# A change to a kernel

A Trainium2 kernel in Tile. Each change is traced through the code before it is run; then its result is given, and at the end why.

## The inputs

From the reference program:

~~~python
D_MODEL = 1024
BATCH = 1
SEQ = 512
DEPTH = 1
ATTN_HEADS = D_MODEL // 256
ATTN_HEAD_DIM = 64
ATTN_V_DIM = 2 * ATTN_HEAD_DIM
ATTN_QK_WIDTH = ATTN_HEADS * 2 * ATTN_HEAD_DIM
ATTN_V_WIDTH = ATTN_HEADS * ATTN_V_DIM
Q_BLOCK = 128
NEG_INF = -1e30
REL_BUCKETS = 32
REL_MAX_DISTANCE = 128
SSM_GROUP_CH = 16
SSM_WIDTH = D_MODEL // 2
SSM_GROUPS = SSM_WIDTH // SSM_GROUP_CH
SSM_STATE = 64
SSM_DT_MIN = 1e-3
SSM_DT_MAX = 1e-1
SSM_EIG_MAX_RE = -1e-4
N_BRANCHES = 2
SPLIT_Q = ATTN_QK_WIDTH
SPLIT_K = SPLIT_Q + ATTN_QK_WIDTH
SPLIT_V = SPLIT_K + ATTN_V_WIDTH
SPLIT_U = SPLIT_V + SSM_WIDTH
IN_WIDTH = SPLIT_U + N_BRANCHES * D_MODEL
MOE_GROUPS = 4
MOE_EXPERTS_PER_GROUP = 8
MOE_EXPERTS = MOE_GROUPS * MOE_EXPERTS_PER_GROUP
MOE_TOP_K = 2
MOE_D_FF = D_MODEL // 2
MOE_BLOCK = 256
NORM_EPS = 1e-6
SUBLN_EPS = 1e-5
kernel_name = 'hybrid_diffattn_s5_hiermoe_block'
~~~

## The kernel

This version passes the check below. Parts that the changes do not touch are left out, as marked.

~~~python
import math
from contextlib import ExitStack
import concourse.bass as bass
import concourse.tile as tile
from concourse import mybir
from concourse._compat import with_exitstack
F32 = mybir.dt.float32
F32R = mybir.dt.float32r
BF16 = mybir.dt.bfloat16
I32 = mybir.dt.int32
AF = mybir.ActivationFunctionType
OP = mybir.AluOpType
AX = mybir.AxisListType
PSUM = bass.MemoryType.PSUM
DRAM = bass.MemoryType.DRAM
T, D = 512, 1024
KC = D // 128
NT = T // 128
NE = 32
CAP = 64
H = 4
NST = 16
MAGIC = 12582912.0
TWO_PI = 2.0 * math.pi
# ... lines 25 to 28 left out
LAMBDA_INIT = 0.8 - 0.6 * math.exp(-0.3 * 0)
SUBLN_EPS = 1e-5
LN2_HI = 0.693359375
LN2_LO = math.log(2.0) - LN2_HI
NWS = 4
NWH = 4
RING = 17
FA, FB = 3, 3
GIVE = [(), (), (0, ), (1, ), (2, 3), (4, ), (5, ), (6, 7)]
COL = {"c": 0, "bada": 8, "g1": 24, "subg": 32, "lre": 33, "lim": 49, "ls": 65, "dsk": 81, "ident": 85, "sel": 213}
NCOL = 217
CST = {"iota": 0, "ustr": 512, "tri": 640, "tri4": 704, "i64": 720, "tok": 784}
NCST = 792
def _ap(t, off, pat):
    a = t[:] if not isinstance(t, bass.AP) else t
    return bass.AP(tensor=a.tensor, offset=a.offset + off, ap=pat)
@with_exitstack
def hybrid_block(ctx: ExitStack, tc: tile.TileContext, x, cols, cst, ada_a, ada_b, b_rows, bc_rows, lamv, relb,
                 onehot, units, rw, rb, bpad, cpad, w_ein, w_eout, out, dbg=None):
    nc = tc.nc
    V, S, G, TE = nc.vector, nc.scalar, nc.gpsimd, nc.tensor
    dbg = dbg or {}
    def dump(name, t):
        if name in dbg:
            nc.sync.dma_start(dbg[name], t)
    per = ctx.enter_context(tc.tile_pool(name="per", bufs=1))
    psum = ctx.enter_context(tc.tile_pool(name="psum", bufs=1, space=PSUM))
    dram = ctx.enter_context(tc.tile_pool(name="dram", bufs=1, space=DRAM))
    def bank(i, shape=(128, 512), name=None):
        return psum.tile(list(shape), F32, tag=f"b{i}", name=name or f"bank{i}")
    p1 = ExitStack()
    late = p1.enter_context(tc.tile_pool(name="late", bufs=1))
    early = p1.enter_context(tc.tile_pool(name="early", bufs=1))
    mid = p1.enter_context(tc.tile_pool(name="mid", bufs=1))
    def t1(tag, shape, dt=F32, name=None):
        pool = late if tag[:-1] == "tmp" else mid if tag[:-1] in ("BT", "CT", "sgA", "xs") else early
        return pool.tile(list(shape), dt, tag=tag, name=name or tag)
    def tt(o, a, b, op, eng=None):
        return (eng or V).tensor_tensor(o, a, b, op=op)
    def ts(o, a, s1, op0, s2=None, op1=None, eng=None):
        (eng or V).tensor_scalar(o, a, s1, s2, op0=op0, **({"op1": op1} if op1 is not None else {}))
    def stt(o, a, s, b, op0, op1, **k):
        V.scalar_tensor_tensor(o, a, s, b, op0=op0, op1=op1, **k)
    def f32(a):
        return a.bitcast(F32)
    colt = per.tile([128, NCOL], F32, name="colt")
    nc.sync.dma_start(colt, cols)
    xs = [per.tile([128, D], F32, name=f"X{i}", tag=f"X{i}") for i in range(NT)]
    for i in range(NT):
        nc.sync.dma_start(xs[i], x[i * 128:(i + 1) * 128, :])
    cstt = per.tile([128, NCST], F32, name="cstt")
    ident = colt[:, COL["ident"]:COL["ident"] + 128]
    iota = cstt[:, 0:512]
    i64 = cstt[:, CST["i64"]:CST["i64"] + 64]
    def col(name, n=1, off=0):
        return colt[:, COL[name] + off:COL[name] + off + n]
    def const(name, v, dt=F32, shape=(128, 1)):
        t = per.tile(list(shape), dt, name=name)
        V.memset(t, v)
        return t
    eps6 = const("eps6", 1e-6)
    halfpi = const("halfpi", math.pi / 2)
    NU = 52
    wu, wst, gate1 = {}, {}, []
    def load(u):
        if u not in wst:
            wst[u] = late.tile([128, 1024], F32, tag="WS", bufs=NWS, name=f"ws{u}")
            nc.sync.dma_start(wst[u], units[u])
    def unit(u):
# ... lines 98 to 104 left out
        hi = mid.tile([128, 1024], F32R, tag="WH", bufs=NWH, name=f"wh{u}")
        lo = mid.tile([128, 1024], F32R, tag="WL", bufs=NWH, name=f"wl{u}")
# ... lines 107 to 110 left out
    def ahead(u):
        for v in range(u, min(u + 2, NU)):
            unit(v)
    def blk(b, n=1):
        if b % 8 == 0:
            ahead(b // 8)
        hi, lo = unit(b // 8)[(b % 8) // 4]
        o = 128 * (b % 4)
        return hi[:, o:o + 128 * n], lo[:, o:o + 128 * n]
    def mm3(o, w, xx, start, stop, w_first=True):
        wh, wl = w
        xh, xl = xx
        prs = ((wh, xh), (wh, xl), (wl, xh))
        for i, (a, b) in enumerate(prs):
            if not w_first:
                a, b = b, a
            TE.matmul(o, a, b, start=start and i == 0, stop=stop and i == 2)
    def mm3x(o, st, mv, start, stop):
        (sh, sl), (mh, ml) = st, mv
        for i, (a, b) in enumerate(((sh, mh), (sh, ml), (sl, mh))):
            TE.matmul(o, a, b, start=start and i == 0, stop=stop and i == 2)
    cact = early.tile([128, KC], F32, name="cact")
    S.activation(cact, col("c", 8), AF.Silu)
    c32 = early.tile([128, KC, 32], F32, name="c32")
    V.tensor_copy(c32, cact[:, :, None].to_broadcast([128, KC, 32]))
    def sl(t, i):
        return t[:, i]
    def pair(shape=(128, 2, 512), name="pair"):
        return psum.tile(list(shape), F32, tag="b23", name=name)
    def two(i, name):
        if i == 0:
            return [bank(0, name=name), bank(1, name=name)]
        t = pair(name=name)
        return [t[:, 0], t[:, 1]]
    prm = early.tile([128, 32, NST], F32, name="prm")
    names = ("lr", "st", "mag", "ang", "k", "r", "ar", "sn", "cs", "are", "aim", "fh", "fl", "f2h", "f2l", "den", "nr",
             "cor", "coi", "t0", "t1", "mag2", "a2r", "a2i", "er", "ei", "nei")
    P_ = {n: prm[:, i] for i, n in enumerate(names)}
    lre, lim, lst = col("lre", NST), col("lim", NST), col("ls", NST)
    ki = early.tile([128, NST], I32, name="ki")
    def exp_(o, v, k, r):
        ts(r, v, -87.0, OP.max, 88.0, OP.min)
        ts(k, r, 1.0 / math.log(2.0), OP.mult, MAGIC, OP.add)
        ts(k, k, -MAGIC, OP.add)
        stt(r, k, -LN2_HI, r, OP.mult, OP.add)
        stt(r, k, -LN2_LO, r, OP.mult, OP.add)
        ts(o, r, 1.0 / 5040, OP.mult)
        for f in (720, 120, 24, 6, 2, 1):
            stt(o, o, 1.0 / f, r, OP.add, OP.mult)
        ts(ki, k, 127.0, OP.add)
        ts(ki, ki, 23, OP.logical_shift_left)
        stt(o, o, 1.0, ki.bitcast(F32), OP.add, OP.mult)
    def params_a():
        p = P_
        ts(p["lr"], lre, -1e-4, OP.min)
        exp_(p["st"], lst, p["k"], p["t1"])
        tt(p["t0"], p["lr"], p["st"], OP.mult)
        exp_(p["mag"], p["t0"], p["k"], p["t1"])
        tt(p["ang"], lim, p["st"], OP.mult)
# ... lines 170 to 172 left out
        for _ in range(2):
# ... lines 174 to 212 left out
    def w32(a):
        return a[:, :, None].to_broadcast([128, NST, 32])
    def v32(a):
        return a.rearrange("p (t h) -> p t h", h=32)
    def rsqrt(o, v, tmp):
        ts(o.bitcast(I32), v.bitcast(I32), -0.5, OP.mult, 1597463007.0, OP.add)
        for _ in range(3):
            stt(tmp, o, -0.5, v, OP.mult, OP.mult)
            tt(tmp, tmp, o, OP.mult)
            stt(o, tmp, 1.5, o, OP.add, OP.mult)
    st4 = per.tile([128, 4, NT], F32, name="st4")
# ... lines 224 to 226 left out
        S.activation(scr, xs[i], AF.Square, accum_out=st4[:, 0, i:i + 1])
# ... lines 228 to 234 left out
    tx = [late.tile([128, 512], F32, tag="mag", bufs=2, name="tx") for i in range(2)]
    BT = [t1(f"BT{i}", [128, 2, 4, 128], name=f"BT{i}") for i in range(2)]
    CT = [t1(f"CT{i}", [128, 2, NST, 32], name=f"CT{i}") for i in range(2)]
    G0 = early.tile([128, 4, 32], F32, name="G0")
    def cmul(o_re, o_im, a_re, a_im, b_re, b_im, tmp):
        tt(o_re, a_re, b_re, OP.mult)
        tt(tmp, a_im, b_im, OP.mult)
        tt(o_re, o_re, tmp, OP.subtract)
        tt(o_im, a_re, b_im, OP.mult)
        tt(tmp, a_im, b_re, OP.mult)
        tt(o_im, o_im, tmp, OP.add)
    def load_bc():
        nc.sync.dma_start(bp, bpad)
        nc.sync.dma_start(CT[0].rearrange("p r t h -> p r (t h)"), cpad)
    def setup_b():
        cmul(v32(bb[0]), v32(bb[1]), w32(P_["cor"]), w32(P_["coi"]), v32(bp[:, 0]), v32(bp[:, 1]), v32(tx[0]))
        cmul(v32(abb[0]), v32(abb[1]), w32(P_["are"]), w32(P_["aim"]), v32(bb[0]), v32(bb[1]), v32(tx[0]))
    def setup_t():
        for i, e in enumerate((bb, abb)):
            for ri in range(2):
                ps = bank(6, name="bt")
                for c in range(4):
                    TE.transpose(ps[:, c * 128:(c + 1) * 128], e[ri][:, c * 128:(c + 1) * 128], ident)
                S.copy(BT[i][:, ri].rearrange("p c s -> p (c s)"), ps)
# ... lines 259 to 263 left out
        ps = bank(6, (128, 4, 32), name="g0")
# ... lines 265 to 272 left out
    def bT(a, c):
        return a[:, 4 * c:4 * c + 4][:, :, None].to_broadcast([128, 4, 128])
# ... lines 275 to 287 left out
        S.activation(sinT[c], ph, AF.Sin, scale=6.283185)
        stt(kk, ph, -1.0, ph, OP.mult, OP.max)
        S.activation(cosT[c], kk, AF.Sin, bias=halfpi, scale=-TWO_PI)
# ... lines 291 to 293 left out
    hh, hl = (per.tile([128, KC, T], F32R, tag=a, name=a) for a in ("hh", "hl"))
    def hT(k):
        return hh[:, k], hl[:, k]
    ADA_TAGS = [["sgA0", "sgA1", "xs0", "xs1"], [("k0", "k1"), ("k2", "k3"), ("v0", "v1"), ("v2", "v3")],
# ... lines 298 to 323 left out
    gsc = early.tile([128, 4, 2, 2], F32, name="gsc")
    def mod_quarter(cc):
# ... lines 326 to 332 left out
        row = early.tile([128, 128], F32, tag="mrow", name="mrow")
# ... lines 334 to 341 left out
    def xpose_x(k):
        xTp[k] = bank(7, name="xT")
        for i in range(NT):
            TE.transpose(xTp[k][:, i * 128:(i + 1) * 128], xs[i][:, k * 128:(k + 1) * 128], ident)
    def make_h(k):
        g = gsc[:, k // 2, 0, k % 2:k % 2 + 1]
        s_ = gsc[:, k // 2, 1, k % 2:k % 2 + 1]
        hf = late.tile([128, T], F32, tag="hf", bufs=2, name="hf")
        S.activation(hT(k)[0], xTp[k], AF.Identity, scale=g, bias=s_)
        S.activation(hf, xTp[k], AF.Identity, scale=g, bias=s_)
        tt(hT(k)[1], hf, f32(hT(k)[0]), OP.subtract)
    acc = two(0, "acc0") + two(1, "acc2") + [bank(m, name=f"acc{m}") for m in (4, 5)]
    def group0(k):
        for m in range(6):
            mm3(acc[m], blk(6 * k + m), hT(k), k == 0, k == KC - 1)
# ... lines 357 to 379 left out
    def q_evac(h, ps):
        qT[h] = t1(f"q{h}", [128, T])
        S.activation(qT[h], ps, AF.Copy, scale=0.125)
# ... lines 383 to 387 left out
    def abank(name="acc"):
        flip[0] ^= 1
        return bank(flip[0], name=name)
    def in_chunk(b0):
        ps = abank()
        for k in range(KC):
            mm3(ps, blk(b0 + k), hT(k), k == 0, k == KC - 1)
            tick()
        return ps
    def do_qk(m):
        ps = in_chunk(48 + 8 * m)
        if m < 2:
            q_evac(2 + m, ps)
        else:
            kT[m - 2] = t1(f"k{m - 2}", [128, T], name=f"kT{m - 2}")
            S.copy(kT[m - 2], ps)
    def do_v():
        ps = [bank(b, name="vps") for b in (0, 1, 5, 6)]
        for k in range(KC):
            xh, xl = hT(k)
            vw = blk(96 + 4 * k, 4)
            for i in range(NT):
                tk = slice(i * 128, (i + 1) * 128)
                mm3x(ps[i], (xh[:, tk], xl[:, tk]), vw, k == 0, k == KC - 1)
                tick()
        for i in range(NT):
            vt[i] = t1(f"v{i}", [128, T], name=f"vt{i}")
            S.copy(vt[i], ps[i])
    SGS = ["BT0", "BT1", "CT0", "CT1"]
    SGA = ["sgA0", "sgA1", "xs0", "xs1"]
    thA, thS = [None] * 4, [None] * 4
    def gate_steps(br, m):
        lst_, tg = ((thA, SGA[m // 2]), (thS, SGS[m // 2]))[br]
        ps = abank()
        for k in range(KC):
            mm3(ps, blk(128 + 64 * br + 8 * m + k), hT(k), k == 0, k == KC - 1)
            yield
        if m % 2 == 0:
            lst_[m // 2] = t1(tg, [128, 2, T], name=f"th{br}{m}")
        S.activation(lst_[m // 2][:, m % 2], ps, AF.Tanh, scale=0.5)
    ygh, ygl = [None] * 4, [None] * 4
    def sh4(a, jj):
        return a[:, 2 * jj:2 * jj + 2, None].to_broadcast([128, 2, 2, 128])
# ... lines 431 to 442 left out
        cs, sn = sh4(cosT[c], jj), sh4(sinT[c], jj)
# ... lines 444 to 450 left out
    def ssm_mag(c):
        mg = late.tile([128, 4, 128], F32, tag="mag", bufs=2, name="mag")
        V.tensor_copy(mg, bT(P_["mag2"], c))
        V.memset(mg[:, :, 0:1], 0.0)
        return mg
    def ssm_scan(c, zz, mg, a):
# ... lines 457 to 460 left out
        if a:
            it = early.tile([128, 4, 4], F32, tag="inj", bufs=2, name="inj")
# ... lines 463 to 469 left out
    def ssm_back(c, zz, x_, jj):
        m12 = t1("tmp0", [128, 2, 2, 2, 128], name="m12")
        m34 = t1("tmp1", [128, 2, 2, 2, 128], name="m34")
        cs, sn = sh4(cosT[c], jj), sh4(sinT[c], jj)
        r4, i4 = (z[:, :, 2 * jj:2 * jj + 2].rearrange("p a j b -> p j a b") for z in zz)
        tt(m12[:, 0], r4, cs, OP.mult)
        tt(m12[:, 1], i4, sn, OP.mult)
        tt(m34[:, 0], i4, cs, OP.mult)
        tt(m34[:, 1], r4, sn, OP.mult)
        for o, m, op in ((x_[0], m12, OP.subtract), (x_[1], m34, OP.add)):
            tt(o[:, 2 * jj:2 * jj + 2, 1:257].rearrange("p j (a b) -> p j a b", a=2), m[:, 0], m[:, 1], op)
    def ssm_states():
        x_ = [t1(f"xs{i}", [128, 4, 257], name="xri"[0:1] + "ri"[i]) for i in range(2)]
        for t in x_:
            V.memset(t[:, :, 0:1], 0.0)
        return x_
    def ssm_y(c, x_):
# ... lines 487 to 499 left out
        f = late.tile([128, T], F32, tag="hf", bufs=2, name="yf")
# ... lines 501 to 508 left out
    def ztiles(c):
        o = 2 * (c % 2)
        return [per.tile([128, 2, 4, 128], F32, tag=f"X{o + i}", name=f"z{i}") for i in range(2)]
# ... lines 512 to 547 left out
    mrd = dram.tile([4, D], F32, name="mrd")
    mvb = {}
    AD_TAGS = ["sgA0", "sgA1", "AD0"]
    def ada_unit(i):
# ... lines 552 to 556 left out
        for j in range(4):
            TE.matmul(mvb[r][32 * j:32 * j + 32], c32[:, k], st[:, 256 * j:256 * j + 256], start=k == 0, stop=k == KC - 1,
                      skip_group_check=True)
        if k == 7:
            mr = early.tile([128, 256], F32, tag="mr", name="mr")
            nc.sync.dma_start(mr, _ap(b_rows, r * D, [[256, 4], [0, 32], [1, 256]]))
            tt(mr, mvb[r], mr, OP.add)
            nc.sync.dma_start(mrd[r:r + 1].rearrange("o (j n) -> (o j) n", j=4), mr[0:128:32])
    oht = late.tile([33, 640], F32, tag="WS", bufs=NWS, name="oht")
    rbt = early.tile([33, H], F32, name="rbt")
    nc.sync.dma_start(oht, onehot)
    nc.sync.dma_start(rbt, relb)
    lamt = early.tile([128, 4, 64], F32, name="lamt")
    nc.sync.dma_start(lamt, _ap(lamv, 0, [[0, 128], [64, 4], [1, 64]]))
    tv = late.tile([4, 640], F32, tag="WS", bufs=NWS, name="tv")
    for j in range(2):
        ps = bank(5 + j, (4, 320), "tvp")
        TE.matmul(ps, rbt, oht[:, 320 * j:320 * j + 320], start=True, stop=True)
        S.copy(tv[:, 320 * j:320 * j + 320], ps)
    tvd = dram.tile([4, 640], F32, name="tvd")
    nc.sync.dma_start(tvd, tv)
    bsd = dram.tile([H, 128, T], F32, name="bsd")
    nc.sync.dma_start(bsd, _ap(tvd, 127, [[640, H], [-1, 128], [1, T]]))
    Bt = {}
    def bias_load(h):
        Bt[h] = t1(f"sin{h}", [128, T], name=f"B{h}")
        nc.sync.dma_start(Bt[h], bsd[h])
    lmt = per.tile([128, 8], F32, name="lmt")
# ... lines 585 to 587 left out
    S.activation(lmt[:, 2:4], lmt[:, 0:2], AF.Exp)
    stt(lmt[:, 4:5], lmt[:, 2:3], LAMBDA_INIT, lmt[:, 3:4], OP.add, OP.subtract)
    nlam = lmt[:, 5:6]
    ts(nlam, lmt[:, 4:5], -1.0, OP.mult)
    g08 = lmt[:, 6:7]
    ts(g08, col("subg"), 1.0 - LAMBDA_INIT, OP.mult)
    NSTEP, NSSM, NADA = 112, 30, 84
    steps = ssm_steps()
    done = [0]
    def tick():
        n = done[0]
        done[0] += 1
        if n >= NSTEP:
            return
        if (n + 1) * NSSM // NSTEP > n * NSSM // NSTEP:
            next(steps, None)
        if n < NADA and (n + 1) * 32 // NADA > n * 32 // NADA:
            ada_unit(n * 32 // NADA)
    for m in range(6):
# ... lines 607 to 609 left out
        for _ in gate_steps(0, m):
# ... lines 611 to 613 left out
    def attn_scores(h, qb):
        if qb == 0:
            r0s[h] = early.tile([128, 5 * NT], F32, tag="r0", bufs=2, name="r0")
        n = 128 * (qb + 1)
        pp = pps[h, qb] = per.tile([128, 2, T], F32, tag=f"X{qb}", name="pp")
        sm = early.tile([128, 8], F32, tag="sm", bufs=4, name="sm")
        ps = two(1, "sc")
        for m in range(2):
            r = slice(64 * m, 64 * m + 64)
            TE.matmul(ps[m][:, :n], qT[h][r, 128 * qb:128 * qb + 128], kT[h][r, :n], start=True, stop=True)
        for m in range(2):
            V.tensor_tensor_reduce(pp[:, m, :n], ps[m][:, :n], Bt[h][:, T - n:], 1.0, -3e38, OP.add, OP.max, sm[:, m:m + 1])
        ts(sm[:, 2:4], sm[:, 0:2], -1.0, OP.mult)
        for m in range(2):
            S.activation(pp[:, m, :n], pp[:, m, :n], AF.Exp, bias=sm[:, 2 + m:3 + m], accum_out=sm[:, 4 + m:5 + m])
        V.reciprocal(sm[:, 6:8], sm[:, 4:6])
        stt(sm[:, 7:8], sm[:, 4:5], sm[:, 7:8], nlam, OP.mult, OP.mult)
        stt(pp[:, 0, :n], pp[:, 1, :n], sm[:, 7:8], pp[:, 0, :n], OP.mult, OP.add)
        sms[h, qb] = sm
    def attn_turn(h, qb):
        tp = bank(7, (128, 4, 128), "wtp")
        for kb in range(qb + 1):
            TE.transpose(tp[:, kb], pps[h, qb][:, 0, 128 * kb:128 * kb + 128], ident)
        wTs[h, qb] = t1(f"tmp{qb % 2}", [128, NT, 128], name="wT")
        S.copy(wTs[h, qb][:, :qb + 1], tp[:, :qb + 1])
    def attn_values(h, qb):
        if qb == 0:
            pvs[h] = bank(4 + h % 2, (128, NT, 128), "pv")
            ofs[h] = late.tile([128, NT, 128], F32, tag="mag", bufs=2, name="of")
        r0 = r0s[h]
        for kb in range(qb + 1):
            TE.matmul(pvs[h][:, qb], wTs[h, qb][:, kb], vt[kb][:, 128 * h:128 * h + 128], start=kb == 0, stop=kb == qb)
        S.activation(ofs[h][:, qb], pvs[h][:, qb], AF.Copy, scale=sms[h, qb][:, 6:7])
        V.tensor_tensor_reduce(scr2, ofs[h][:, qb], ofs[h][:, qb], 1.0, 0.0, OP.mult, OP.add, r0[:, 4 + qb:5 + qb])
    def attn_norm(h):
        r0 = r0s[h]
        ts(r0[:, 4:8], r0[:, 4:8], 1.0 / 128, OP.mult, SUBLN_EPS, OP.add)
        rsqrt(r0[:, 8:12], r0[:, 4:8], r0[:, 12:16])
        for qb in range(NT):
            ts(ofs[h][:, qb], ofs[h][:, qb], r0[:, 8 + qb:9 + qb], OP.mult)
    def attn_out(h):
        tp = bank(6, (128, NT, 128), "otp")
        for qb in range(NT):
            TE.transpose(tp[:, qb], ofs[h][:, qb], ident)
        f = late.tile([128, T], F32, tag="hf", bufs=2, name="of")
        yah[h] = t1(f"q{h}", [128, T], F32R, name=f"yah{h}")
        yal[h] = t1(f"k{h}", [128, T], F32R, name=f"yal{h}")
        tpf = tp.rearrange("p a b -> p (a b)")
        S.activation(yah[h], tpf, AF.Copy, scale=g08)
        ts(f, tpf, g08, OP.mult)
        dump(f"o{h}", f)
        tt(yal[h], f, f32(yah[h]), OP.subtract)
    ysh, ysl = [None] * 4, [None] * 4
    def fill_steps():
# ... lines 668 to 670 left out
        for i in range(4):
            pl, pg = two(i % 2, "plg")
            for o, ps in ((0, pg), (4, pl)):
# ... lines 674 to 676 left out
                if ps is pg:
                    th = late.tile([128, T], F32, tag="mag", bufs=2, name="thg")
                    S.activation(th, pg, AF.Tanh, scale=0.5)
            f = late.tile([128, T], F32, tag="hf", bufs=2, name="ysf")
            stt(f, th, 1.0, pl, OP.add, OP.mult)
            dump(f"ysf{i}", f)
            ysh[i] = t1(f"v{i}", [128, T], F32R, name=f"ysh{i}")
            ysl[i] = t1(f"sin{i}", [128, T], F32R, name=f"ysl{i}")
            S.copy(ysh[i], f)
            tt(ysl[i], f, f32(ysh[i]), OP.subtract)
    fills = fill_steps()
    def fill(n):
        for _ in range(n):
            next(fills, None)
    scr2 = early.tile([128, 128], F32, name="scr2")
    seq = [(h, qb) for h in range(H) for qb in range(NT)]
    NA = len(seq)
    with tc.manual_schedule(engines={mybir.EngineType.PE}):
        for t in range(NA + 3):
# ... lines 696 to 705 left out
            if 1 <= t < NA + 1:
                attn_turn(*seq[t - 1])
            if t >= 4 and t % 4 == 2:
                attn_out(t // 4 - 1)
            fill(FB)
        for _ in fills:
            pass
    xs = [per.tile([128, D], F32, name=f"x1_{i}", tag=f"X{i}") for i in range(NT)]
    for i in range(NT):
        nc.sync.dma_start(xs[i], x[i * 128:(i + 1) * 128, :])
    gate1.append(t1("tmp0", [128, D], name="gate1"))
    g2s = t1("tmp1", [128, D], name="g2s")
    sh2 = [late.tile([128, T], F32, tag="mag", bufs=2, name=f"sh2{i}") for i in range(2)]
    gate2 = per.tile([128, D], F32, name="gate2")
    g2row = late.tile([128, D], F32, tag="WS", bufs=NWS, name="g2row")
    nc.sync.dma_start(g2row, _ap(bc_rows, 0, [[0, 128], [1, D]]))
    nc.sync.dma_start(gate1[0], _ap(mrd, 0, [[0, 128], [1, D]]))
    for q in range(2):
        nc.sync.dma_start(sh2[q], _ap(mrd, D + T * q, [[0, 128], [1, T]]))
    nc.sync.dma_start(g2s, _ap(mrd, 2 * D, [[0, 128], [1, D]]))
    nc.sync.dma_start(gate2, _ap(mrd, 3 * D, [[0, 128], [1, D]]))
    stt(g2s, g2s, 1.0, g2row, OP.add, OP.mult)
    mh, ml = (per.tile([128, NT, D], F32R, tag=a, name=b) for a, b in (("hh", "mh"), ("hl", "ml")))
    for i in range(4):
        m2s = []
        for m in (2 * i, 2 * i + 1):
# ... lines 732 to 742 left out
            dump(f"m2_{m}", m2)
            m2s.append(m2)
        for j in range(2):
            cs = slice(256 * i + 128 * j, 256 * i + 128 * j + 128)
            v = m2s[j].rearrange("p (i t) -> p i t", t=128)
            S.activation(mh[:, :, cs], v, AF.Copy, scale=0.5)
            stt(ml[:, :, cs], v, 0.5, f32(mh[:, :, cs]), OP.mult, OP.subtract)
    rwt = late.tile([128, KC, 36], F32, name="rwt")
    nc.sync.dma_start(rwt, rw)
    crow = late.tile([128, 36], F32, name="crow")
    nc.sync.dma_start(crow, _ap(rb, 0, [[0, 128], [1, 36]]))
    ubf = late.tile([128, 128], BF16, name="ubf")
    V.tensor_copy(ubf, cstt[:, CST["ustr"]:CST["ustr"] + 128])
    obf = per.tile([128, 128], BF16, name="obf")
    V.memset(obf, 1.0)
    Msum = [per.tile([128, NE], BF16, name=f"Ms{i}") for i in range(NT)]
    Rm = per.tile([128, NT, NE], F32, name="Rm")
    Cw = per.tile([128, NT, NE], F32, name="Cw")
    cwt = per.tile([128, NT, NE // 2, 6], F32R, name="cwt")
    nx = per.tile([128, NT, 8], F32, name="nx")
    La = per.tile([128, NT, 36], F32, name="La")
    rk32 = per.tile([128, NT, 4, 8], F32, name="rk32")
    oga = per.tile([128, NT, 4], F32, name="oga")
    zz = per.tile([128, 8, NT], F32, name="zz")
    e4 = per.tile([128, NT, 4], F32, name="e4")
    o1, o2 = (per.tile([128, NT, 32], F32, name=a) for a in ("o1", "o2"))
    Ma = per.tile([128, NT, 4, 8], BF16, name="Ma")
# ... lines 770 to 772 left out
    h2h, h2l, xg_ = ([None] * NT for _ in range(3))
    def n_(i, j):
        return nx[:, i, j:j + 1]
    def inv_norm(i, s_):
        v, y, t = n_(i, 4), n_(i, 5), n_(i, 6)
        S.activation(t, s_, AF.Sqrt, bias=eps6, scale=1.0 / D)
        ts(v, s_, 1.0 / D, OP.mult, 1e-6, OP.add)
        V.reciprocal(y, t)
        stt(t, y, -0.5, v, OP.mult, OP.mult)
        tt(t, t, y, OP.mult)
        stt(n_(i, 7), t, 1.5, y, OP.add, OP.mult)
        return n_(i, 7)
    def rank_of(rk, v, n, g, tri):
        sh_ = [128, g, n, n]
        gt = late.tile(sh_, BF16, tag=f"gt{n}", name="gt")
        eq = late.tile(sh_, BF16, tag=f"eq{n}", name="eq")
        vj, vi = v[:, :, None, :].to_broadcast(sh_), v[:, :, :, None].to_broadcast(sh_)
        tt(gt, vj, vi, OP.is_gt)
        tt(eq, vj, vi, OP.is_equal)
        tt(eq, eq, tri[:, None].to_broadcast(sh_), OP.mult)
        tt(gt, gt, eq, OP.add)
        V.tensor_reduce(rk, gt, axis=AX.X, op=OP.add)
    def x1_part(i, c0, n, ps):
        cs = slice(c0, c0 + n)
        tt(xs[i][:, cs], xs[i][:, cs], ps, OP.add)
        if c0 == 0:
            xg_[i] = late.tile([128, D], F32, tag="WS", bufs=NWS, name="xg")
        tt(xg_[i][:, cs], xs[i][:, cs], g2s[:, cs], OP.mult, eng=V if c0 else G)
        S.activation(ps, xs[i][:, cs], AF.Square, accum_out=n_(i, 1 if c0 else 0))
        if c0:
            tt(n_(i, 0), n_(i, 0), n_(i, 1), OP.add)
        if c0 + n == D:
            dump(f"x1_{i}", xs[i])
            inv_norm(i, n_(i, 0))
    def mtile(k, i):
        ks = slice(128 * k, 128 * k + 128)
        return mh[:, i, ks], ml[:, i, ks]
    turned, nturn, last = {}, [0], [None]
    def turn(src_, key):
        nturn[0] ^= 1
        tp = bank(7, (128, 4, 128), "h2tp") if nturn[0] else pair((128, 8, 128), "h2tp")
        n = src_.shape[1] // 128
        for k in range(n):
            TE.transpose(tp[:, k], src_[:, 128 * k:128 * k + 128], ident)
        turned[key] = late.tile([128, 4, 128], F32, tag="hf", bufs=2, name="h2T")
        S.copy(turned[key][:, :n], tp[:, :n])
    def logits(lp, key, c0, n):
        for k in range(n // 128):
            TE.matmul(lp, turned[key][:, k], rwt[:, c0 // 128 + k], start=k == 0, stop=k == n // 128 - 1,
                      skip_group_check=True)
    P0 = per.tile([128, NT, 2, CAP], F32R, name="P0")
    lp4 = bank(6, (128, NT + 1, 72), "lp4")
    lps = [lp4[:, i, :36] for i in range(NT + 1)]
    def stage_t(i, c0=0, n=T):
        turn(xg_[i][:, c0:c0 + n], (i, c0))
    def stage_l(i, c0=0, n=T):
        logits(lps[i], (i, c0), c0, n)
        L = La[:, i]
# ... lines 831 to 834 left out
        if c0 + n < D:
            return
        stt(L, L, n_(i, 7), crow, OP.mult, OP.add)
        dump(f"lg{i}", L)
        rank_of(rk32[:, i], L[:, 4:36].rearrange("p (g e) -> p g e", e=8), 8, 4, tri8)
        rk4 = late.tile([128, 1, 4], F32, tag="rk4", name="rk4")
        rank_of(rk4, L[:, None, 0:4], 4, 1, tri4)
        ts(oga[:, i], rk4[:, 0], 0.0, OP.is_equal)
        stt(Ma[:, i], rk32[:, i], 2.0, oga[:, i][:, :, None].to_broadcast([128, 4, 8]), OP.is_lt, OP.mult)
    def stage_h(i):
        h2f = xg_[i]
        h2h[i], h2l[i] = mh[:, i], ml[:, i]
        for q in range(2):
            cs = slice(512 * q, 512 * q + 512)
            stt(h2f[:, cs], h2f[:, cs], n_(i, 7), sh2[q], OP.mult, OP.add)
        for q in range(2):
            cs = slice(512 * q, 512 * q + 512)
            S.copy(h2h[i][:, cs], h2f[:, cs])
            tt(h2l[i][:, cs], h2f[:, cs], f32(h2h[i][:, cs]), OP.subtract, eng=G)
    def stage_r(i):
        M = Ma[:, i].rearrange("p g e -> p (g e)")
        rp = lp4[:, i, 36:68]
        TE.matmul(rp, ubf, M, start=True, stop=i == 0, skip_group_check=True)
        if i:
            TE.matmul(rp, obf, Msum[i - 1], start=False, stop=True, skip_group_check=True)
        stt(Rm[:, i], M, -1000.0, rp, OP.mult, OP.add)
        last[0] = tt(P0[:, i], i64[:, None, :].to_broadcast([128, 2, CAP]), Rm[:, i, 0:2, None].to_broadcast([128, 2, CAP]),
           OP.is_equal)
        if i:
            tt(Msum[i], Msum[i - 1], M, OP.add)
        else:
            V.tensor_copy(Msum[i], M)
    def xg_mm(xg, P, i):
        l = P[:, i].rearrange("p a b -> p (a b)")
        for q in range(2):
            for w, hx in enumerate((h2h, h2l)):
                TE.matmul(xg[q], l, hx[i][:, 512 * q:512 * q + 512], start=i == 0 and w == 0, stop=i == NT - 1 and w == 1)
    def weights():
        lg = La[:, :, 0:4]
        def z3(j, n):
            return zz[:, j][:, :, None].to_broadcast([128, NT, n])
        V.tensor_reduce(zz[:, 0], lg, axis=AX.X, op=OP.max)
        tt(e4, lg, z3(0, 4), OP.subtract)
        S.activation(e4, e4, AF.Exp)
        V.tensor_reduce(zz[:, 1], e4, axis=AX.X, op=OP.add)
        ogb = oga[:, :, :, None].to_broadcast([128, NT, 4, 8])
        stt(o1.rearrange("p t (g e) -> p t g e", e=8), rk32, 0.0, ogb, OP.is_equal, OP.mult)
        tt(o2, Ma2, o1, OP.subtract)
        for j, o in ((0, o1), (1, o2)):
            tt(Cw, La[:, :, 4:36], o, OP.mult)
            V.tensor_reduce(zz[:, 2 + j], Cw, axis=AX.X, op=OP.add)
        tt(zz[:, 4], zz[:, 3], zz[:, 2], OP.subtract)
        S.activation(zz[:, 4], zz[:, 4], AF.Exp)
        stt(zz[:, 5], zz[:, 4], 1.0, zz[:, 1], OP.add, OP.mult)
        V.reciprocal(zz[:, 6], zz[:, 5])
        tt(zz[:, 7], zz[:, 6], zz[:, 4], OP.mult)
        tt(o1, o1, z3(6, 32), OP.mult)
# ... lines 892 to 895 left out
        V.tensor_copy(hi, c4)
        tt(cwt[:, :, :, 1:4:2], c4, f32(hi), OP.subtract)
        V.tensor_copy(cwt[:, :, :, 4:6], cstt[:, CST["tok"]:CST["tok"] + 2 * NT].rearrange("p (t b) -> p t b", b=2)[
            :, :, None, :].to_broadcast([128, NT, NE // 2, 2]))
        cnt = bank(6, (128, NE), "cnt")
        TE.matmul(cnt, obf, Msum[NT - 1], start=True, stop=True)
        V.tensor_reduce(cf, cnt, axis=AX.X, op=OP.max)
        V.tensor_copy(ci, cf)
    cf = per.tile([128, 1], F32, name="cf")
    ci = per.tile([128, 1], I32, name="ci")
# ... lines 906 to 909 left out
    def stage_x(i):
        xg_mm(xg0, P0, i)
    t_, l_, r_, h_, x_ = stage_t, stage_l, stage_r, stage_h, stage_x
    beside = {(0, 4): [(t_, 0)], (0, 6): [(t_, 1)],
              (1, 0): [(l_, 0)], (1, 1): [(t_, 2)], (1, 2): [(l_, 1), (t_, 0, T)], (1, 4): [(t_, 3)],
              (1, 5): [(l_, 2), (l_, 0, T), (h_, 0)], (1, 7): [(l_, 3)],
              (2, 2): [(t_, 1, T)], (2, 4): [(r_, 0)], (2, 5): [(l_, 1, T), (h_, 1)],
              (3, 2): [(x_, 0)], (3, 4): [(t_, 2, T)], (3, 6): [(r_, 1)], (3, 8): [(l_, 2, T), (h_, 2)],
              (3, 12): [(t_, 3, T, 256)],
              (3, 15): [(x_, 1), (l_, 3, T, 256), (t_, 3, 768, 256), (r_, 2), (l_, 3, 768, 256), (h_, 3), (x_, 2), (r_, 3),
                        (x_, 3)]}
    with tc.manual_schedule(engines={mybir.EngineType.PE}):
# ... lines 922 to 931 left out
        for i in range(NT):
            ps = bank((5, 0, 1, 0)[i], name="po2")
            n = T if i < 3 else 256
            for s_ in range(KC * T // n):
                k, c0 = s_ % KC, n * (s_ // KC)
                if c0 and k == 0:
                    ps = bank(1, name="po2")
                mm3x(ps[:, c0:c0 + n], mtile(k, i), [w[:, c0:c0 + n] for w in unit(48 + k // 2)[k % 2]], k == 0, k == KC - 1)
                if k == KC - 1:
                    x1_part(i, T + c0, n, ps[:, c0:c0 + n])
                for f, *a in beside.get((i, s_), ()):
                    f(*a)
            if i == 0:
                xg0 = [bank(4 + q, name="xg") for q in range(2)]
    dump("Rm", Rm)
    p1.close()
    p2 = ctx.enter_context(tc.tile_pool(name="p2", bufs=1, reuse_waits="tile"))
    p2r = ctx.enter_context(tc.tile_pool(name="p2r", bufs=1, reuse_waits="tile"))
    NP = NE // 2
    ring = {}
    nring = [1]
    def slot(name):
        nring[0] += 1
        return p2r.tile([128, 2, D], F32, tag=f"r{nring[0] % RING}", name=name)
    def fetch(p):
        if p >= NP or p in ring:
            return
        r = []
        for q in range(6):
            for e in range(2):
                t = slot(f"w{p}_{q}_{e}")
                src_ = w_ein[2 * p + e, 256 * q:256 * q + 256] if q < 4 else w_eout[2 * p + e, 256 * (q - 4):256 * (q - 3)]
                nc.sync.dma_start(t, src_.rearrange("(k p) f -> p k f", p=128))
                r.append(t)
        ring[p] = r
    disp = {}
    def xpose(dst, src_, n, b):
        for q in range(0, n, 4):
            tp = bank(b + (q // 4) % 2, (128, 4, 128), "xtp")
            for k in range(4):
                TE.transpose(tp[:, k], src_[:, 128 * (q + k):128 * (q + k) + 128], ident)
            (S.copy if q else V.tensor_copy)(dst[:, q:q + 4], tp)
    def chosen(p):
        if p == 0:
            return P0
        P = p2.tile([128, NT, 2, CAP], F32R, tag="P", name="P")
        tt(P, i64[:, None, None, :].to_broadcast([128, NT, 2, CAP]),
           Rm[:, :, 2 * p:2 * p + 2, None].to_broadcast([128, NT, 2, CAP]), OP.is_equal)
        return P
    def rows_out(xg):
        xsb = p2.tile([128, D], F32, tag="xsb", name="xsb")
        for q in range(2):
            (S.copy if q else V.tensor_copy)(xsb[:, 512 * q:512 * q + 512], xg[q])
        return xsb
    def rows_turn(xsb):
        xT = p2.tile([128, KC, 128], F32, tag="xT", name="xT")
        xpose(xT, xsb, KC, 6)
        return xT
    def places(p, P):
        ix = bank(6, (128, 6), "ix")
        for i in range(NT):
            TE.matmul(ix, P[:, i].rearrange("p a b -> p (a b)"), cwt[:, i, p], start=i == 0, stop=i == NT - 1)
        ws = p2.tile([128, 8], F32, tag="ws", bufs=3, name="ws")
        V.tensor_copy(ws[:, 0:6], ix)
        for e in range(2):
            r = slice(64 * e, 64 * e + 64)
            tt(ws[r, 6:7], ws[r, 2 * e:2 * e + 1], ws[r, 2 * e + 1:2 * e + 2], OP.add)
        ts(ws[:, 7:8], ws[:, 4:5], -1.0, OP.add)
        PT = p2.tile([128, T], F32R, tag="PT", bufs=2, name="PT")
        ts(PT, iota, ws[:, 7:8], OP.is_equal)
        disp[p] = (None, ws, PT)
    def act(hid):
        a = p2.tile([128, 512], F32, tag="yf", name="sa")
        S.activation(a, hid[0], AF.Silu)
        tt(a, a, hid[1], OP.mult)
        return a
    def act_turn(a):
        hT_ = p2.tile([128, 4, 128], F32, tag="hT", name="hT")
        xpose(hT_, a, 4, 7)
        return hT_
    def weigh(p, yb):
        ys = []
        for q in range(2):
            if p < NP - 1:
                yf, yh, yl = (p2.tile([128, 512], t, tag=a, name=a) for a, t in (("yf", F32), ("yh", F32R), ("yl", F32R)))
            else:
                yf = p2r.tile([128, 2, D], F32, tag=f"r{q}", name="yf")[:, 0, :512]
                yh, yl = (p2r.tile([128, 2, D], F32R, tag=f"r{2 + 2 * j + q}", name="y")[:, 0, :512] for j in range(2))
            stt(yf, yb[q], disp[p][1][:, 6:7], gate2[:, 512 * q:512 * q + 512], OP.mult, OP.mult)
            S.copy(yh, yf)
            tt(yl, yf, f32(yh), OP.subtract)
            ys.append((yh, yl))
        return ys
    def give(p, ys, i, q, b):
        cs = slice(512 * q, 512 * q + 512)
        ps = bank(b, name="cb")
        for w in range(2):
            TE.matmul(ps, disp[p][2][:, 128 * i:128 * i + 128], ys[q][w], start=w == 0, stop=w == 1)
        tt(xs[i][:, cs], xs[i][:, cs], ps, OP.add)
    def overflow():
        cov = p2.tile([128, NT, NE], F32, tag="P", name="cov")
        ts(cov, Rm, CAP - 1000.0, OP.is_ge)
        tt(cov, cov, Cw, OP.mult)
        covd = dram.tile([NE, 128, NT], F32, name="covd")
        for i in range(NT):
            nc.sync.dma_start(covd[:, :, i].rearrange("e p -> p e"), cov[:, i])
        with tc.For_i(0, NE) as e:
            cv = p2.tile([128, NT], F32, tag="cv", name="cv")
            nc.sync.dma_start(cv, covd[bass.ds(e, 1)].rearrange("e p t -> p (e t)"))
            for i in range(NT):
                xsb = p2.tile([128, D], F32, tag="xsb", name="oxs")
                tt(xsb, f32(h2h[i]), f32(h2l[i]), OP.add)
                xT = p2.tile([128, KC, 128], F32, tag="xT", name="oxT")
                xpose(xT, xsb, KC, 6)
                hid = [bank(q, name="ohid") for q in range(2)]
                for kq in range(4):
                    w = slot("ow")
                    nc.sync.dma_start(w, w_ein[bass.ds(e, 1), 256 * kq:256 * kq + 256].rearrange("e (k p) f -> p (e k) f", p=128))
                    for kk in range(2):
                        k = 2 * kq + kk
                        for q in range(2):
                            TE.matmul(hid[q], xT[:, k], w[:, kk, 512 * q:512 * q + 512], start=k == 0, stop=k == KC - 1)
                hT_ = act_turn(act(hid))
                yb = [bank(4 + q, name="oyb") for q in range(2)]
                for fq in range(2):
                    w = slot("ow")
                    nc.sync.dma_start(w, w_eout[bass.ds(e, 1), 256 * fq:256 * fq + 256].rearrange("e (k p) f -> p (e k) f", p=128))
                    for kk in range(2):
                        f = 2 * fq + kk
                        for q in range(2):
                            TE.matmul(yb[q], hT_[:, f], w[:, kk, 512 * q:512 * q + 512], start=f == 0, stop=f == 3)
                for q in range(2):
                    cs = slice(512 * q, 512 * q + 512)
                    yf = p2.tile([128, 512], F32, tag="yf", name="oyf")
                    stt(yf, yb[q], cv[:, i:i + 1], gate2[:, cs], OP.mult, OP.mult)
                    tt(xs[i][:, cs], xs[i][:, cs], yf, OP.add)
    for i in range(2):
        p2r.tile([128, 2, D], F32, tag=f"r{i}", name="low")
    ctx.enter_context(tc.manual_schedule(engines={mybir.EngineType.SP, mybir.EngineType.PE}))
    fetch(0)
    fetch(1)
    xT = rows_turn(rows_out(xg0))
    P = P0
    ys = pend = None
    for p in range(NP):
        fetch(p)
        fetch(p + 1)
        if p:
            ys = weigh(p - 1, yb)
        hid = [bank(q, name="hid") for q in range(2)]
        for k in range(KC):
            for q in range(2):
                for e in range(2):
                    TE.matmul(hid[q][64 * e:64 * e + 64], xT[:, k, 64 * e:64 * e + 64],
                              ring[p][2 * (k // 2) + e][:, k % 2, 512 * q:512 * q + 512], start=k == 0, stop=k == KC - 1,
                              skip_group_check=True)
            if p:
                for n in GIVE[k]:
                    give(p - 1, ys, n % 4, n // 4, 4 + n % 2)
        a = act(hid)
        if p == 0:
            with tc.issue_after(last[0].ins):
                weights()
            places(0, P0)
        if p + 1 < NP:
            P = chosen(p + 1)
            xg = [bank(4 + q, name="xg") for q in range(2)]
            for i in range(NT):
                if i == 2:
                    hT_ = act_turn(a)
                xg_mm(xg, P, i)
            places(p + 1, P)
            xsb = rows_out(xg)
        else:
            hT_ = act_turn(a)
        yb = two(1, "yb")
        for f in range(4):
            for q in range(2):
                for e in range(2):
                    TE.matmul(yb[q][64 * e:64 * e + 64], hT_[:, f, 64 * e:64 * e + 64],
                              ring[p][8 + 2 * (f // 2) + e][:, f % 2, 512 * q:512 * q + 512], start=f == 0, stop=f == 3,
                              skip_group_check=True)
            if f == 0 and p + 1 < NP:
                xT = rows_turn(xsb)
    ov = nc.values_load(ci[0:1, 0:1], min_val=0, max_val=2 * T)
    with tc.If(ov > CAP):
        overflow()
    fg = slot("fg")[:, 0]
    nc.sync.dma_start(fg, _ap(bc_rows, D, [[0, 128], [1, D]]))
    def finish(i):
        fo = slot("fo")
        S.activation(fo[:, 1], xs[i], AF.Square, accum_out=n_(i, 2))
        r_ = inv_norm(i, n_(i, 2))
        stt(fo[:, 0], xs[i], r_, fg, OP.mult, OP.mult)
        nc.sync.dma_start(out[128 * i:128 * i + 128, :], fo[:, 0])
    ys = weigh(NP - 1, yb)
    for i in range(NT):
        for q in range(2):
            give(NP - 1, ys, i, q, (0, 1, 4, 5, 6, 7)[(2 * i + q) % 6])
        finish(i)
_INS = []
def _layout(inputs):
    import numpy as np
    g = {k: np.asarray(v) for k, v in inputs.items()}
    f = np.float32
    L = {}
    L["x"] = g["x"][0]
    wa = g["w_ada"][0].reshape(KC, 128, 6, 4, 256)
    ba = g["b_ada"][0].reshape(6, D)
    def colv(v):
        return v.reshape(-1, 128).T
    def states(v):
        return v.reshape(NST, 2, 64).transpose(1, 2, 0).reshape(128, NST)
    sel = np.zeros((128, 4), f)
    for j in range(4):
        sel[32 * j, j] = 1
    L["cols"] = np.concatenate([
        colv(g["c"][0]), colv(ba[1]), colv(ba[0]), colv(g["norm1_g"][0]), g["subln_g"][0][:, None],
# ... lines 1150 to 1155 left out
    L["cst"] = np.concatenate([
        np.tile(iot, (128, 1)), np.triu(np.ones((128, 128), f), 1),
        np.tile(np.tril(np.ones((8, 8), f), -1).reshape(1, 64), (128, 1)),
        np.tile(np.tril(np.ones((4, 4), f), -1).reshape(1, 16), (128, 1)), np.tile(iot[:64] - 1000, (128, 1)), tok], 1)
# ... lines 1160 to 1162 left out
    L["b_rows"] = ba[2:]
    L["bc_rows"] = np.stack([g["norm2_g"][0], g["final_g"]])
    L["lamv"] = np.stack([g["lambda_q1"][0], g["lambda_k1"][0], g["lambda_q2"][0], g["lambda_k2"][0]])
    L["relb"] = np.concatenate([g["rel_bias"], np.ones((1, H), f)], 0)
# ... lines 1167 to 1178 left out
    def kblocks(m):
        return [m[:, :, 128 * j:128 * j + 128].transpose(0, 1, 2) for j in range(m.shape[2] // 128)]
    blocks = []
    g0 = np.concatenate([u, q[:, :, :256]], 2)
    for kc in range(KC):
        for m in range(6):
            blocks.append(g0[kc, :, 128 * m:128 * m + 128])
    def bym(mat):
        for m in range(mat.shape[2] // 128):
            for kc in range(mat.shape[0]):
                blocks.append(mat[kc, :, 128 * m:128 * m + 128])
    bym(q[:, :, 256:])
    bym(k)
    for kc in range(KC):
        for j in range(4):
            blocks.append(v[kc, :, 128 * j:128 * j + 128])
    bym(ga)
    wg = g["w_glu"][0].reshape(4, 128, 1024)
    for m in range(4):
        for off in (512, 0):
            for kc in range(4):
                blocks.append(wg[kc, :, off + 128 * m:off + 128 * m + 128])
    pa = g["w_proj_attn"][0].reshape(4, 128, 1024)
    pss = g["w_proj_ssm"][0].reshape(4, 128, 1024)
    for m in range(8):
        for mat in (pa, pss):
            for kc in range(4):
                blocks.append(mat[kc, :, 128 * m:128 * m + 128])
    wo = g["w_out"][0].reshape(KC, 128, 1024)
    for half in range(2):
        for kc in range(KC):
            for j in range(4):
                blocks.append(wo[kc, :, 512 * half + 128 * j:512 * half + 128 * j + 128])
    L["units"] = np.stack(blocks).reshape(52, 8, 128, 128).transpose(0, 2, 1, 3).reshape(52, 128, 1024)
    r = np.concatenate([g["w_router_group"][0], g["w_router_expert"][0].transpose(1, 0, 2).reshape(D, NE)], 1)
# ... lines 1214 to 1216 left out
    cp = np.zeros((2, 2, 64, NST, 2, 16), f)
    for n_, (bm, cm) in enumerate((("ssm_b_re", "ssm_c_re"), ("ssm_b_im", "ssm_c_im"))):
        bb = g[bm][0].reshape(NST, 2, 64, 16)
        cc = g[cm][0].reshape(NST, 2, 16, 64)
        for j in range(2):
            bp[n_, j, :, :, j] = bb[:, j].transpose(1, 0, 2)
            cp[n_, j, :, :, j] = cc[:, j].transpose(2, 0, 1)
    L["bpad"] = bp.reshape(2, 128, 512).transpose(1, 0, 2)
    L["cpad"] = cp.reshape(2, 128, 512).transpose(1, 0, 2)
    L["w_ein"] = g["w_expert_in"][0]
    L["w_eout"] = g["w_expert_out"][0]
    return {k: np.ascontiguousarray(v) for k, v in L.items()}
def kernel(**inputs):
    import numpy as np
    import concourse.bacc as bacc
    from concourse.bass_utils import run_bass_kernel_spmd
    arrays = _layout(inputs)
    nc = bacc.Bacc("TRN2", target_bir_lowering=False, num_devices=1, dynamic_dma_scratch_size=1024)
    args = [nc.dram_tensor(k, a.shape, mybir.dt.from_np(a.dtype), kind="ExternalInput").ap() for k, a in arrays.items()]
    o = nc.dram_tensor("out", (T, D), F32, kind="ExternalOutput").ap()
    with tile.TileContext(nc, schedule_with_timeline_sim=True) as tc:
        hybrid_block(tc, *args, o)
    r = run_bass_kernel_spmd(nc, [arrays], core_ids=[0])
    return r.results[0]["out"].reshape(1, T, D)
~~~

## The check

Each version is built for the chip and then run in the instruction-level simulator with its race detector on. The run must end, and the outputs must be finite and agree with the reference within bounds. A version can fail by a data race, a semaphore race, a deadlock, NaN or inf, wrong values, a read of memory that it has not written, or a refusal by the build. The simulator fills memory that was never written with NaN and refuses most reads of bytes that still belong to an earlier tile. Tile gives a tile its slot at its first write; tiles of one tag take their slots in the order in which the code first writes them, while other ready work may be reordered; a deadlock over slots is found when the kernel is built.

## Change 1, to the kernel above

~~~diff
--- before.py
+++ after.py
@@ -950,9 +950,11 @@
     NP = NE // 2
     ring = {}
     nring = [1]
-    def slot(name):
-        nring[0] += 1
-        return p2r.tile([128, 2, D], F32, tag=f"r{nring[0] % RING}", name=name)
+    def slot(name, n=None, t=F32):
+        if n is None:
+            n = nring[0] = nring[0] + 1
+        return p2r.tile([128, 2, D], t, tag=f"r{n % RING}", name=name)
+    base = nring[0] + 1 + 12 * (NP - 1)
     def fetch(p):
         if p >= NP or p in ring:
             return
@@ -960,7 +962,11 @@
         for q in range(6):
             for e in range(2):
                 t = slot(f"w{p}_{q}_{e}")
-                src_ = w_ein[2 * p + e, 256 * q:256 * q + 256] if q < 4 else w_eout[2 * p + e, 256 * (q - 4):256 * (q - 3)]
+                if q >= 4 and p == NP - 1:
+                    t = t.rearrange("p k (j c) -> p (k j) c", c=T)
+                    src_ = w_eout[2 * p + e, :, T * (q - 4):T * (q - 3)]
+                else:
+                    src_ = w_ein[2 * p + e, 256 * q:256 * q + 256] if q < 4 else w_eout[2 * p + e, 256 * (q - 4):256 * (q - 3)]
                 nc.sync.dma_start(t, src_.rearrange("(k p) f -> p k f", p=128))
                 r.append(t)
         ring[p] = r
@@ -1005,23 +1011,19 @@
         S.activation(a, hid[0], AF.Silu)
         tt(a, a, hid[1], OP.mult)
         return a
-    def act_turn(a):
-        hT_ = p2.tile([128, 4, 128], F32, tag="hT", name="hT")
+    def act_turn(a, tag="hT"):
+        hT_ = p2.tile([128, 4, 128], F32, tag=tag, name="hT")
         xpose(hT_, a, 4, 7)
         return hT_
-    def weigh(p, yb):
-        ys = []
-        for q in range(2):
-            if p < NP - 1:
-                yf, yh, yl = (p2.tile([128, 512], t, tag=a, name=a) for a, t in (("yf", F32), ("yh", F32R), ("yl", F32R)))
-            else:
-                yf = p2r.tile([128, 2, D], F32, tag=f"r{q}", name="yf")[:, 0, :512]
-                yh, yl = (p2r.tile([128, 2, D], F32R, tag=f"r{2 + 2 * j + q}", name="y")[:, 0, :512] for j in range(2))
-            stt(yf, yb[q], disp[p][1][:, 6:7], gate2[:, 512 * q:512 * q + 512], OP.mult, OP.mult)
-            S.copy(yh, yf)
-            tt(yl, yf, f32(yh), OP.subtract)
-            ys.append((yh, yl))
-        return ys
+    def weigh(p, yb, q):
+        if p < NP - 1:
+            yf, yh, yl = (p2.tile([128, 512], t, tag=a, name=a) for a, t in (("yf", F32), ("yh", F32R), ("yl", F32R)))
+        else:
+            yf, yh, yl = (slot("y", base + 2 * j + q, t)[:, 0, :512] for j, t in enumerate((F32, F32R, F32R)))
+        stt(yf, yb[q], disp[p][1][:, 6:7], gate2[:, 512 * q:512 * q + 512], OP.mult, OP.mult)
+        S.copy(yh, yf)
+        tt(yl, yf, f32(yh), OP.subtract)
+        return yh, yl
     def give(p, ys, i, q, b):
         cs = slice(512 * q, 512 * q + 512)
         ps = bank(b, name="cb")
@@ -1045,16 +1047,16 @@
                 xpose(xT, xsb, KC, 6)
                 hid = [bank(q, name="ohid") for q in range(2)]
                 for kq in range(4):
-                    w = slot("ow")
+                    w = slot("ow", base + 12 + kq)
                     nc.sync.dma_start(w, w_ein[bass.ds(e, 1), 256 * kq:256 * kq + 256].rearrange("e (k p) f -> p (e k) f", p=128))
                     for kk in range(2):
                         k = 2 * kq + kk
                         for q in range(2):
                             TE.matmul(hid[q], xT[:, k], w[:, kk, 512 * q:512 * q + 512], start=k == 0, stop=k == KC - 1)
-                hT_ = act_turn(act(hid))
+                hT_ = act_turn(act(hid), "yh")
                 yb = [bank(4 + q, name="oyb") for q in range(2)]
                 for fq in range(2):
-                    w = slot("ow")
+                    w = slot("ow", base + 12 + 4 * fq)
                     nc.sync.dma_start(w, w_eout[bass.ds(e, 1), 256 * fq:256 * fq + 256].rearrange("e (k p) f -> p (e k) f", p=128))
                     for kk in range(2):
                         f = 2 * fq + kk
@@ -1070,6 +1072,8 @@
     ctx.enter_context(tc.manual_schedule(engines={mybir.EngineType.SP, mybir.EngineType.PE}))
     fetch(0)
     fetch(1)
+    fgr = p2.tile([8, 128], F32, name="fgr")
+    nc.sync.dma_start(fgr, bc_rows[1:2].rearrange("o (j c) -> (o j) c", c=128))
     xT = rows_turn(rows_out(xg0))
     P = P0
     ys = pend = None
@@ -1077,7 +1081,7 @@
         fetch(p)
         fetch(p + 1)
         if p:
-            ys = weigh(p - 1, yb)
+            ys = [weigh(p - 1, yb, q) for q in range(2)]
         hid = [bank(q, name="hid") for q in range(2)]
         for k in range(KC):
             for q in range(2):
@@ -1105,30 +1109,53 @@
         else:
             hT_ = act_turn(a)
         yb = two(1, "yb")
+        if p == NP - 1:
+            break
         for f in range(4):
             for q in range(2):
                 for e in range(2):
                     TE.matmul(yb[q][64 * e:64 * e + 64], hT_[:, f, 64 * e:64 * e + 64],
                               ring[p][8 + 2 * (f // 2) + e][:, f % 2, 512 * q:512 * q + 512], start=f == 0, stop=f == 3,
                               skip_group_check=True)
-            if f == 0 and p + 1 < NP:
+            if f == 0:
                 xT = rows_turn(xsb)
     ov = nc.values_load(ci[0:1, 0:1], min_val=0, max_val=2 * T)
     with tc.If(ov > CAP):
         overflow()
-    fg = slot("fg")[:, 0]
-    nc.sync.dma_start(fg, _ap(bc_rows, D, [[0, 128], [1, D]]))
-    def finish(i):
-        fo = slot("fo")
-        S.activation(fo[:, 1], xs[i], AF.Square, accum_out=n_(i, 2))
-        r_ = inv_norm(i, n_(i, 2))
-        stt(fo[:, 0], xs[i], r_, fg, OP.mult, OP.mult)
-        nc.sync.dma_start(out[128 * i:128 * i + 128, :], fo[:, 0])
-    ys = weigh(NP - 1, yb)
-    for i in range(NT):
-        for q in range(2):
-            give(NP - 1, ys, i, q, (0, 1, 4, 5, 6, 7)[(2 * i + q) % 6])
-        finish(i)
+    fg = p2.tile([128, D], F32, tag="xsb", name="fg")
+    for q in range(2):
+        ps = bank(6 + q, name="fgp")
+        for j in range(4):
+            TE.matmul(ps[:, 128 * j:128 * j + 128], ident[0:8, 4 * q + j:4 * q + j + 1].to_broadcast([8, 128]), fgr,
+                      start=True, stop=True, skip_group_check=True)
+        S.copy(fg[:, 512 * q:512 * q + 512], ps)
+    S.activation(st4[:, 0, 0:1], eps6, AF.Sqrt)
+    fo = [slot("fo") for _ in range(NT)]
+    ys = []
+    for q in range(2):
+        cs = slice(512 * q, 512 * q + 512)
+        for f in range(4):
+            for e in range(2):
+                TE.matmul(yb[q][64 * e:64 * e + 64], hT_[:, f, 64 * e:64 * e + 64], ring[NP - 1][8 + 2 * q + e][:, f],
+                          start=f == 0, stop=f == 3, skip_group_check=True)
+        ys.append(weigh(NP - 1, yb, q))
+        for i in range(NT):
+            give(NP - 1, ys, i, q, (0, 1, 4, 5)[i])
+            S.activation(fo[i][:, 1, cs], xs[i][:, cs], AF.Square, accum_out=n_(i, q))
+            if q == 0:
+                ts(n_(i, 2), n_(i, 0), 1.0 / D, OP.mult, 1e-6, OP.add)
+                tt(fo[i][:, 0, cs], xs[i][:, cs], fg[:, cs], OP.mult, eng=G)
+            else:
+                v, y, t, r_ = (n_(i, j) for j in (3, 4, 5, 6))
+                stt(v, n_(i, 1), 1.0 / D, n_(i, 2), OP.mult, OP.add)
+                S.activation(t, v, AF.Sqrt)
+                V.reciprocal(y, t)
+                stt(t, y, -0.5, v, OP.mult, OP.mult)
+                tt(t, t, y, OP.mult)
+                stt(r_, t, 1.5, y, OP.add, OP.mult)
+                S.activation(fo[i][:, 0, :512], fo[i][:, 0, :512], AF.Copy, scale=r_)
+                stt(fo[i][:, 0, cs], xs[i][:, cs], r_, fg[:, cs], OP.mult, OP.mult)
+                nc.sync.dma_start(out[128 * i:128 * i + 128, :], fo[i][:, 0])
 _INS = []
 def _layout(inputs):
     import numpy as np
~~~

### Trace

1. Hunks in order.
 - `slot` gains `n` and `t`; `base` is added (ring tags of `p2r`).
 - `fetch`: for p=15, q=4,5, a tile is viewed as [128,4,512] and takes a column half of `w_eout`.
 - `act_turn` gains a tag; `weigh` handles one q and, for the last pair, uses tags from `base`.
 - `overflow`: explicit slots, and hT goes to tag "yh".
 - `fgr` [8,128] is new in `p2`, with one DMA on SP.
 - The loop calls `weigh` per q and breaks at p=15 before the yb matmuls.
 - Tail: `fg` in tag "xsb" built by PE into banks 6,7; a Sqrt into `st4`; four `fo` slots; a per-half loop over yb, weigh, give (banks 0,1,4,5), squares, norm and output.

2. Slot numbers. `nring=[1]`, so `base` = 2+12·15 = 182. `fetch(0)` takes n=2..13, `fetch(1)` 14..25, `fetch(14)` 170..181, `fetch(15)` 182..193. Modulo 17, p=14 holds tags 0..11 and p=15 holds 12..16,0..6. Within p=15, `w_ein` is 182..189 (tags 12..16,0,1,2) and `w_eout` is 190..193 (tags 3..6). `base` therefore names the first slot of the last pair.

3. Does the last `weigh` overwrite live weights? It takes `base + 2*j + q`: q=0 gives 182,184,186 (tags 12,14,16); q=1 gives 183,185,187 (tags 13,15,0). All six are `w_ein` tiles, whose last readers are the hid matmuls of p=15, earlier on PE. The six are distinct, so q=1 need not wait for q=0's give. The tags of `w_eout` are not among them. Closed.

4. Column-half view. `t.rearrange("p k (j c) -> p (k j) c", c=T)` turns [2,1024] into [4,512] with a uniform 512-element step inside a partition, so dim 0 alone still names partitions. The source `w_eout[2p+e, :, 512(q-4):…]` is [512,512], rearranged to [128,4,512]; shapes agree. The reader `ring[15][8 + 2*q + e][:, f]` takes list index 8,9 for q=0 and 10,11 for q=1, and row block f holds rows 128f..128f+127. `hT_[:, f]` holds the same contraction block. Output columns are 512q..512q+511. Right.

5. Does holding `hT_` and `w_eout` across the If deadlock the overflow block? `hT_` (tag "hT", one buffer) is written at p=15 and now last read after the If. Inside, `act_turn(act(hid), "yh")` avoids that tag. Tag "yh" was last held by weigh(14), q=1, read by give n=4..7 at k=5..7 of p=15, all earlier. Its size, 4·128·4 = 2048 bytes, equals [128,512] F32R. Overflow slots are 194..197 and 194,198, tags 7..11: p=14 weights, already consumed, apart from live 3..6. Its banks are 0,1,4,5,6,7; `yb` sits in "b23". Tags xsb, xT, yf and P have no later reader of an old tile. No circular hold.

6. `fo = slot("fo")` four times: nring stands at 193, because overflow no longer advances it, so 194..197, tags 7..10, first written after the If. They collide neither with tags 12..16,0 nor with 3..6.

7. SP order. `fgr`'s DMA follows `fetch(1)`, whose n=19..25 reuse tags 2..8 and wait for p=0's hid reads. Could PE wait for `fgr` in turn? Its only reader is the tail matmul, while p=0's hid needs just `fetch(0)` and xT. No cycle. weigh(14) for both q, then gives of q=0 before q=1, keeps the one-buffer "yh"/"yl" order: q=1's write waits for gives n=0..3, and PE reaches these at k=2..4, without needing q=1.

8. Space. `p2r` is 17·8192 = 139264. `p2`: xsb 4096, xT 4096, P 2048, PT 4096, yf/yh/yl 6144, hT 2048, ws 96, cv 32, fgr 512 = 23068. Printed `per`: X 16384, hh+hl 32768, gate2 4096, cstt 3168, P0 2048, cwt 1536, and the small tiles (colt padded to 896) about 4.5 KiB, in all about 65408. Sum about 227740 of 229376; with a 1024-byte scratch, about 228352, leaving roughly 600 bytes after the added 512. Some `per` lines may be left out (770–772, 906–909), so this cannot be closed to the byte. No line shows it exceeded; the risk stays open.

9. `fg` by PE. lhsT is `ident[0:8, 4q+j]` broadcast to [8,128], rhs `fgr` [8,128]. out[m,n] = Σk ident[k,4q+j]·fgr[k,n] = fgr[4q+j,n], which is final_g[128(4q+j)+n], since `bc_rows[1:2]` is the second row. Both operands are F32 on partitions 0..7, all written. Four start=True groups share a bank at disjoint columns. The Trainium skill on PSUM states that `first_mm` clears bits, not data, and none of these accumulates later, so earlier columns survive. `S.copy` moves the result to SBUF. Tag "xsb" was last read by `rows_turn` for p=15 or by overflow. Closed.

10. yb accumulation. For q, f=0..3 and e=0,1 write partitions 0..63 and 64..127: separate quadrants, so the two open groups do not clear each other's bits. q=0 lies in bank 2 and q=1 in bank 3, so weigh(q=0) on V reads a different bank from q=1's matmuls.

11. Norm. `accum_out=n_(i,q)` fills columns 0 and 1. q=0: n2 = n0/D + 1e-6. q=1: v = n1/D + n2, the whole mean plus eps. Then t=√v, y=1/t, t=−0.5·y·v·y, r=(t+1.5)·y, a correct Newton step. nx has 8 columns and 3..6 are used. The accumulator overwrites rather than needing a clear: `x1_part` adds columns 0 and 1 without a memset, and that result is the norm. Is any column unwritten? n2 and n0 precede every use for each i.

12. Output. Half 0 is `xs*fg` on G (all SBUF, legal), later scaled in place by `AF.Copy, scale=r_`; half 1 is xs·r·fg. xs half 0 is final after its q=0 give, because q=1 touches only 512..1023. The DMA reads `fo[i][:, 0]` after both writers. The scratch squares go to `[:, 1]`. G's write precedes S's through tile dependencies. No read outside what was written.

13. `S.activation(st4[:, 0, 0:1], eps6, AF.Sqrt)` writes a scratch column whose printed use is the first norm; eps6 is set by memset and 1e-6 is positive, so no NaN. The break keeps `yb`, `hT_` and `disp[15]` defined; the three `ws` and two `PT` buffers are not re-requested after places(15).

14. Weighing. No fault of order, index or value was found. The riskiest new access is the last `weigh` into ring tags beside late-read weights, closed by `base + 2*j + q` covering only `w_ein` slots. What remains is the 512 added bytes in a nearly full SBUF, with a refusal by the build as the lesser possibility. The forecast is a pass.

Verdict before the run: it passes the check (chance of passing: 83 in 100).

### Result

The version passed the check.

## Why change 1 passed

A near version deadlocked:

~~~text
DeadlockException: Deadlock detected!
Tile hT_6816 (needed by I-6749, BassTileConditionalBlock from kernel.py::1122) is waiting for a slot of tag 'hT' (without tag= or offset=, a tile's tag is its name) of pool 'p2' (bufs=1); all of that tag's slots are held by hT_6727.
If the tiles on a line above must be live at the same time, raise bufs= for their tag or give some of them another tag.
  line 1263, in kernel: with tile.TileContext(nc, schedule_with_timeline_sim=True) as tc:
~~~

From that version to this one (the hunks that bear on the fault; one other is left out):

~~~diff
--- before.py
+++ after.py
@@ -951,7 +951,9 @@
     ring = {}
     nring = [1]
-    def slot(name):
-        nring[0] += 1
-        return p2r.tile([128, 2, D], F32, tag=f"r{nring[0] % RING}", name=name)
+    def slot(name, n=None, t=F32):
+        if n is None:
+            n = nring[0] = nring[0] + 1
+        return p2r.tile([128, 2, D], t, tag=f"r{n % RING}", name=name)
+    base = nring[0] + 1 + 12 * (NP - 1)
     def fetch(p):
         if p >= NP or p in ring:
@@ -1010,6 +1012,6 @@
         tt(a, a, hid[1], OP.mult)
         return a
-    def act_turn(a):
-        hT_ = p2.tile([128, 4, 128], F32, tag="hT", name="hT")
+    def act_turn(a, tag="hT"):
+        hT_ = p2.tile([128, 4, 128], F32, tag=tag, name="hT")
         xpose(hT_, a, 4, 7)
         return hT_
@@ -1047,5 +1048,5 @@
                 hid = [bank(q, name="ohid") for q in range(2)]
                 for kq in range(4):
-                    w = slot("ow")
+                    w = slot("ow", base + 12 + kq)
                     nc.sync.dma_start(w, w_ein[bass.ds(e, 1), 256 * kq:256 * kq + 256].rearrange("e (k p) f -> p (e k) f", p=128))
                     for kk in range(2):
@@ -1053,8 +1054,8 @@
                         for q in range(2):
                             TE.matmul(hid[q], xT[:, k], w[:, kk, 512 * q:512 * q + 512], start=k == 0, stop=k == KC - 1)
-                hT_ = act_turn(act(hid))
+                hT_ = act_turn(act(hid), "yh")
                 yb = [bank(4 + q, name="oyb") for q in range(2)]
                 for fq in range(2):
-                    w = slot("ow")
+                    w = slot("ow", base + 12 + 4 * fq)
                     nc.sync.dma_start(w, w_eout[bass.ds(e, 1), 256 * fq:256 * fq + 256].rearrange("e (k p) f -> p (e k) f", p=128))
                     for kk in range(2):
~~~

Moving the last pair's `yb` matmuls past `tc.If(ov > CAP)` makes two holdings outlive `overflow()`: `hT_`, and the ring tags of the last `w_eout`. Tag "hT" has one buffer. An `overflow()` that asks for it needs a release that only a matmul after the block can give, while that matmul comes after the block in the written order, which `tc.manual_schedule` keeps on PE.

The near version's message shows this: hT_6816, needed by the conditional block, waits for tag 'hT', held by hT_6727, the last pair's `hT_`, the one earlier tile of that tag still read after the block. There `overflow()` called `act_turn(act(hid))`. Here it calls `act_turn(act(hid), "yh")`. Tag "yh" is free by then, since its last readers are pair 14's gives, and its size also fits: 2048 bytes.

The ring is guarded in the same way. The near version's `slot("ow")` would take 24 numbers per traced body, 194 to 217, and 207 to 210 fall on tags 3 to 6, where the last `w_eout` sits. That second block is likely; the message names only 'hT'. Now `base + 12 + kq` and `base + 12 + 4 * fq` stay on tags 7 to 11, held before by pair 14's consumed weights.

In the kernel before the change both matmul groups preceded the If, so neither holding reached it. The deciding rule, that a one-buffer tag must be released before its next tile, comes from the message and the check's text.

The trace in hindsight. The forecast was right. Step 5 decided it: it asked about `hT_` across the If, and closed both the "yh" tag and ring tags 7 to 11.

Step 8 has false sums. "= 23068" is 23168. The small tiles at "about 4.5 KiB" are 5408 bytes with `colt`, about 5.3 KiB; only that figure gives the 65408 written there. "Sum about 227740" is 227840. "about 228352, leaving roughly 600 bytes" is 228864 with the scratch, 512 below 229376. The pass settles that the space sufficed; left-out lines kept that step from closing.

Step 14's "riskiest new access is the last `weigh`" is not borne out: the near run failed on tag 'hT' at the conditional block, the place step 5 had closed.

The simulator pass leaves behaviour on the chip not run.

To carry over. When a tile's last read is moved past a conditional block, list every one-buffer tag and ring number that the block itself requests, and check that none is still held by a tile read after it.
